# A change to a kernel

A Trainium2 kernel in Tile for eight cores. Each change is traced through the code before it is run; then its result is given, and at the end why.

## The reference

~~~python
import jax, jax.numpy as jnp
from jax import lax
import numpy as np
D_MODEL = 1024
BATCH = 1
SEQ = 512
DEPTH = 2
N_MIXERS = 2
ATTN_PAIRS = ((128, 1), (512, 4), (2048, 16))
N_ATTN_GROUPS = len(ATTN_PAIRS)
HEADS_PER_GROUP = 8
HEAD_DIM = D_MODEL // HEADS_PER_GROUP
ATTN_WIDTH = HEADS_PER_GROUP * HEAD_DIM
QKV_WIDTH = N_ATTN_GROUPS * 3 * ATTN_WIDTH
N_ALIBI_HEADS = N_ATTN_GROUPS * HEADS_PER_GROUP
Q_BLOCK = 128
POOL_WINDOWS = (2, 4, 8, 16)
POOL_GROUPS = len(POOL_WINDOWS)
POOL_GROUP_DIM = D_MODEL // POOL_GROUPS
D_FF = ((8 * D_MODEL + 3 * 256 - 1) // (3 * 256)) * 256
N_ATTN_LAYERS = (DEPTH + 1) // 2
N_POOL_LAYERS = DEPTH // 2
RMS_EPS = 1e-6
kernel_name = "dilated_attn_pool_hybrid_trunk"
def rmsnorm(x, g):
    xf = x.astype(jnp.float32)
    y = xf * lax.rsqrt(jnp.mean(xf * xf, axis=-1, keepdims=True) + RMS_EPS)
    return (y * g.astype(jnp.float32)).astype(x.dtype)
def alibi_slopes():
    n = N_ALIBI_HEADS
    return jnp.exp2(-8.0 * jnp.arange(1, n + 1, dtype=jnp.float32) / n)
def dilated_window_attention(q, k, v, window, dil, slopes):
    B, S, H, D = q.shape
    L = S // dil
    w_sub = window // dil
    nb = -(-L // Q_BLOCK)
    Lp = nb * Q_BLOCK
    pad = Lp - L
    Bd = B * dil
    def fold(a):
        return a.reshape(B, L, dil, H, D).transpose(0, 2, 1, 3, 4).reshape(Bd, L, H, D)
    def band(a):
        a = jnp.pad(a, ((0, 0), (Q_BLOCK, pad), (0, 0), (0, 0))).reshape(Bd, nb + 1, Q_BLOCK, H, D)
        return jnp.concatenate([a[:, :-1], a[:, 1:]], axis=2)
    qb = jnp.pad(fold(q), ((0, 0), (0, pad), (0, 0), (0, 0))).reshape(Bd, nb, Q_BLOCK, H, D)
    kb = band(fold(k))
    vb = band(fold(v))
    s = jnp.einsum('bnqhd,bnkhd->bnhqk', qb, kb) * (D ** -0.5)
    qi = jnp.arange(Q_BLOCK)[:, None]
    ki = jnp.arange(2 * Q_BLOCK)[None, :]
    delta = Q_BLOCK + qi - ki
    blk = jnp.arange(nb)[:, None, None]
    key_idx = blk * Q_BLOCK + ki[None] - Q_BLOCK
    valid = (delta >= 0)[None] & (delta <= w_sub)[None] & (key_idx >= 0)
    bias = -slopes[:, None, None] * (delta * dil).astype(jnp.float32)[None]
    s = s + bias[None, None]
    s = jnp.where(valid[None, :, None], s, -jnp.inf)
    m = jnp.max(s, axis=-1, keepdims=True)
    p = jnp.exp(s - m)
    den = jnp.sum(p, axis=-1, keepdims=True)
    o = jnp.einsum('bnhqk,bnkhd->bnqhd', p / den, vb)
    lse = (m + jnp.log(den))[..., 0].transpose(0, 1, 3, 2)
    o = o.reshape(Bd, Lp, H, D)[:, :L]
    o = o.reshape(B, dil, L, H, D).transpose(0, 2, 1, 3, 4).reshape(B, S, H, D)
    lse = lse.reshape(Bd, Lp, H)[:, :L]
    lse = lse.reshape(B, dil, L, H).transpose(0, 2, 1, 3).reshape(B, S, H)
    return o, lse
def dilated_attention_mixer(h, w_qkv, w_out):
    B, S, _ = h.shape
    qkv = (h @ w_qkv).astype(jnp.float32).reshape(B, S, N_ATTN_GROUPS, 3, HEADS_PER_GROUP, HEAD_DIM)
    slopes = alibi_slopes().reshape(N_ATTN_GROUPS, HEADS_PER_GROUP)
    outs, lses = [], []
    for g, (window, dil) in enumerate(ATTN_PAIRS):
        o, lse = dilated_window_attention(qkv[:, :, g, 0], qkv[:, :, g, 1], qkv[:, :, g, 2], window, dil, slopes[g])
        outs.append(o)
        lses.append(lse)
    o = jnp.stack(outs, axis=0)
    wts = jax.nn.softmax(jnp.stack(lses, axis=0), axis=0)
    o = jnp.sum(wts[..., None] * o, axis=0).reshape(B, S, ATTN_WIDTH)
    return o.astype(h.dtype) @ w_out
def trailing_mean(u, w):
    B, S, C = u.shape
    c = jnp.cumsum(u, axis=1)
    shifted = jnp.concatenate([jnp.zeros((B, w, C), u.dtype), c[:, :S - w]], axis=1)
    count = jnp.minimum(jnp.arange(1, S + 1), w).astype(jnp.float32)[None, :, None]
    return (c - shifted) / count
def pooling_mixer(h, w_in, w_group, scale):
    B, S, _ = h.shape
    u = (h @ w_in).astype(jnp.float32).reshape(B, S, POOL_GROUPS, POOL_GROUP_DIM)
    ys = [trailing_mean(u[:, :, g], w) - u[:, :, g] for g, w in enumerate(POOL_WINDOWS)]
    y = jnp.stack(ys, axis=2)
    y = jnp.einsum('bsgc,gcd->bsgd', y, w_group.astype(jnp.float32)).reshape(B, S, D_MODEL)
    return (y * scale.astype(jnp.float32)).astype(h.dtype)
def swiglu_ffn(h, w_gate_up, w_down):
    gu = h @ w_gate_up
    gate, up = gu[..., :D_FF], gu[..., D_FF:]
    return (jax.nn.silu(gate) * up) @ w_down
def setup_float32(seed: int = 0) -> dict:
    key = jax.random.key(0)
    ks = jax.random.split(key, 13)
    f32 = jnp.float32
    nA, nP = N_ATTN_LAYERS, N_POOL_LAYERS
    return {
        "x": jax.random.normal(ks[0], (BATCH, SEQ, D_MODEL), f32),
        "attn_norm": 1.0 + 0.02 * jax.random.normal(ks[1], (nA, D_MODEL), f32),
        "w_qkv": jax.random.normal(ks[2], (nA, D_MODEL, QKV_WIDTH), f32) * D_MODEL ** -0.5,
        "w_attn_out": jax.random.normal(ks[3], (nA, ATTN_WIDTH, D_MODEL), f32) * ATTN_WIDTH ** -0.5,
        "pool_norm": 1.0 + 0.02 * jax.random.normal(ks[4], (nP, D_MODEL), f32),
        "w_pool_in": jax.random.normal(ks[5], (nP, D_MODEL, D_MODEL), f32) * D_MODEL ** -0.5,
        "w_pool_group": jax.random.normal(ks[6], (nP, POOL_GROUPS, POOL_GROUP_DIM, POOL_GROUP_DIM), f32) * POOL_GROUP_DIM ** -0.5,
        "pool_scale": 0.5 + 0.1 * jax.random.normal(ks[7], (nP, D_MODEL), f32),
        "ffn_norm": 1.0 + 0.02 * jax.random.normal(ks[8], (DEPTH, D_MODEL), f32),
        "w_ffn_gate_up": jax.random.normal(ks[9], (DEPTH, D_MODEL, 2 * D_FF), f32) * D_MODEL ** -0.5,
        "w_ffn_down": jax.random.normal(ks[10], (DEPTH, D_FF, D_MODEL), f32) * D_FF ** -0.5,
        "final_norm": 1.0 + 0.02 * jax.random.normal(ks[11], (D_MODEL,), f32),
    }
def reference_float32(x, attn_norm, w_qkv, w_attn_out, pool_norm, w_pool_in, w_pool_group, pool_scale,
              ffn_norm, w_ffn_gate_up, w_ffn_down, final_norm):
    for i in range(DEPTH):
        j = i // N_MIXERS
        if i % N_MIXERS == 0:
            x = x + dilated_attention_mixer(rmsnorm(x, attn_norm[j]), w_qkv[j], w_attn_out[j])
        else:
            x = x + pooling_mixer(rmsnorm(x, pool_norm[j]), w_pool_in[j], w_pool_group[j], pool_scale[j])
        x = x + swiglu_ffn(rmsnorm(x, ffn_norm[i]), w_ffn_gate_up[i], w_ffn_down[i])
    return rmsnorm(x, final_norm)
_drawn_inputs = setup_float32
def setup_float32(seed=0):
    import zlib
    import numpy as np
    out = dict(_drawn_inputs(seed))
    spreads = {}
    factors = {'attn_norm': 4.712, 'pool_norm': 7.691, 'ffn_norm': 2.917, 'final_norm': 2.83}
    for name, (base, spread) in spreads.items():
        noise = np.random.default_rng([zlib.crc32(name.encode()), seed]).standard_normal(out[name].shape)
        drawn = base * np.exp(spread * noise) if base else spread * noise
        out[name] = __import__('jax').numpy.asarray(drawn.astype(out[name].dtype))
    for name, factor in factors.items():
        out[name] = (out[name] * factor).astype(out[name].dtype)
    return out
def setup_inputs():
    return {k: jnp.asarray(v).astype(jnp.bfloat16) for k, v in setup_float32(0).items()}
def reference(**inputs):
    out = reference_float32(**{k: v.astype(jnp.float32) for k, v in inputs.items()})
    return jax.tree.map(lambda v: v.astype(jnp.bfloat16), out)
~~~

## The kernel

This version passes the check below. Parts that the changes do not touch are left out, as marked.

~~~python
import numpy as np
import ml_dtypes
import concourse.bass as bass
import concourse.tile as tile
from concourse import mybir
from concourse.masks import make_identity
BF = mybir.dt.bfloat16
F32 = mybir.dt.float32
F32R = mybir.dt.float32r
ALU = mybir.AluOpType
ACTF = mybir.ActivationFunctionType
AX = mybir.AxisListType
GROUP = [list(range(8))]
CORES = ("core_a", "core_b", "hbm")
EPS = 1e-6
ENG = mybir.EngineType
NEG = -1.0e30
def input_shard_spec():
    return {
        "w_attn_out": (None, None, CORES),
        "w_ffn_down": (None, None, CORES),
        "ffn_norm": (None, CORES),
        "pool_norm": (None, CORES),
        "pool_scale": (None, CORES),
    }
def _token_order():
    s = np.arange(128)
    return 4 * (s % 32) + s // 32
def _tables():
# ... lines 30 to 52 left out
    for core in range(8):
        w = (2, 4, 8, 16)[core // 2]
        for kind in range(3):
            off = 128 if kind == 2 else 0
            lag = off + q[None, :] - q[:, None]
            cnt = np.minimum(q + 1, w) if kind == 0 else np.full(128, w)
            mat = ((lag >= 0) & (lag < w)) / cnt[None, :].astype(np.float32)
            mat = mat - (lag == 0)
# ... lines 61 to 63 left out
def kernel(tc, ins, outs):
# ... lines 65 to 69 left out
    t_dist = nc.inline_tensor(dist_np, name="t_dist")
    t_band = nc.inline_tensor(band_np, name="t_band")
    x_d = ins["x"][0]
    out_d = outs[0][0]
    wq_d = ins["w_qkv"][0].rearrange("(k p) (b c) -> p k b c", p=128, b=9)
    wo_d = ins["w_attn_out"][0].rearrange("(k p) c -> p k c", p=128)
    wpi_d = ins["w_pool_in"][0].rearrange("(k p) c -> p k c", p=128)
    wpg_d = ins["w_pool_group"][0].rearrange("g (k p) c -> p g k c", p=128)
    wgu_d = [ins["w_ffn_gate_up"][l].rearrange("(k p) (u c) -> p k u c", p=128, u=2) for l in range(2)]
    wd_d = [ins["w_ffn_down"][l].rearrange("(r i) c -> i r c", r=8) for l in range(2)]
    J_SLOTS = (8, 8, 6)
    with ExitStack() as ctx:
        sb = ctx.enter_context(tc.sbuf_pool(name="sb", bufs=1))
        wk = ctx.enter_context(tc.sbuf_pool(name="wk", bufs=2))
        ps = ctx.enter_context(tc.psum_pool(name="ps", bufs=1))
        free_banks = list(range(8))
        held = {}
        def bank(shape, dtype=F32, hold=None):
            i = free_banks.pop(0)
            if hold is None:
                free_banks.append(i)
            else:
                held[hold] = i
            return ps.tile(shape, dtype, name="mm", tag=f"mm{i}", bufs=1)
        def let_go(key):
            if key in held:
                free_banks.append(held.pop(key))
        ident_b = sb.tile([128, 128], BF, name="ident_b")
        ident_r = sb.tile([128, 128], F32R, name="ident_r")
        ident_f = ident_r[:].bitcast(F32)
        ones_r = sb.tile([128, 128], F32R, name="ones_r")
        ones_b = sb.tile([128, 256], BF, name="ones_b")
        slp = sb.tile([128, 3], F32, name="slp")
        dist = sb.tile([128, 6, 128], BF, name="dist", tag="XD")
        bias = sb.tile([128, 2, 4, 128], F32, name="bias")
        band = sb.tile([128, 3, 128], BF, name="band")
        g_rows = sb.tile([8, 128], BF, name="g_rows")
        g_attn_f = sb.tile([128, 8], F32, name="g_attn_f")
        gv_b = sb.tile([128, 4], BF, name="gv_b")
        gv = sb.tile([128, 5], F32, name="gv")
        gfin = sb.tile([128, 128], BF, name="gfin")
        expo = sb.tile([128, 8], F32, name="expo")
        x_nat = [sb.tile([128, 1024], BF, name=f"x_nat{n}", tag=f"X{n}" if n else "weffx") for n in range(4)]
        x_own = sb.tile([128, 512], BF, name="x_own")
        wfp = [sb.tile([128, 2, 8, 128], F32R, name=f"wf{g}", tag=f"W{g}") for g in range(3)]
        wf = {3 * g + j: wfp[g][:, j] for g in range(3) for j in range(2)}
        wv = [sb.tile([128, 8, 128], BF, name=f"wv{g}") for g in range(3)]
        wo = sb.tile([128, 8, 128], BF, name="wo")
        wgu = [
            [sb.tile([128, 4, 2, 352], BF, name=f"wgu{l}{a}", tag=f"W{a}" if l else f"G{a}") for a in range(2)] for l in range(2)
        ]
        wd1p = sb.tile([128, 2, 8, 128], BF, name="wd1p", tag="W2")
        wd = [[sb.tile([128, 8, 128], BF, name=f"wd0{j}")[:] for j in range(3)]]
        wd.append([wd1p[:, 0], wd1p[:, 1], sb.tile([128, 8, 128], BF, name="wd12")[:]])
        wpi = [sb.tile([128, 4, 256], BF, name=f"wpi{a}", tag="XD" if a else "X1") for a in range(2)]
        wpg = sb.tile([128, 2, 128], BF, name="wpg")
        xT = [sb.tile([128, 8, 256], BF, name=f"xT{h}") for h in range(2)]
        xTf = [sb.tile([128, 8, 256], F32R, name=f"xTf{h}", tag=f"xTf{h}") for h in range(2)]
        late = [sb.tile([128, 2048], F32, name=f"late{l}", tag=f"xTf{l}") for l in range(2)]
        wgr = [late[l][:, 0:768].bitcast(BF).rearrange("p (k c) -> p k c", k=8) for l in range(2)]
        o_own = [sb.tile([128, 256], BF, name=f"o_own{h}") for h in range(2)]
        o_all = [sb.tile([128, 8, 256], BF, name=f"o_all{h}") for h in range(2)]
        res = [sb.tile([128, 512], F32R if s == 2 else F32, name=f"res{s}") for s in range(3)]
        x_own_g = late[0][:, 1280:1792]
        resg = [late[0][:, 768 + 128 * n : 896 + 128 * n] for n in range(4)]
        r32 = [sb.tile([128, 2], F32, name=f"r32{h}") for h in range(2)]
        xg0 = [sb.tile([128, 256], BF, name=f"xg0{h}") for h in range(2)]
        xg = {(s, n): sb.tile([128, 128], BF, name=f"xg{s}{n}", tag=f"xg{n}") for s in (1, 2) for n in range(4)}
        xa0 = [sb.tile([128, 8, 256], BF, name=f"xa0{h}") for h in range(2)]
        xa1 = [sb.tile([128, 8, 128], BF, name=f"xa1{n}") for n in range(4)]
        ssc = [[sb.tile([128, 2], F32, name=f"ssc{s}{h}") for h in range(2)] for s in range(3)]
        ssa = {(s, h): sb.tile([128, 9, 2], F32, name=f"ssa{s}{h}") for s in (0, 2) for h in range(2)}
        ssa1 = [sb.tile([128, 9], F32, name=f"ssa1{n}") for n in range(4)]
        hT = [[[sb.tile([128, 256], BF, name=f"hT{l}{h}{j}", tag=f"hT{h}{j}") for j in range(3)] for h in range(2)] for l in range(2)]
        hA = [[[sb.tile([128, 8, 256], BF, name=f"hA{h}{j}") for j in range(3)] for h in range(2)]]
        hA.append(hA[0])
        fin = [sb.tile([128, 65], F32, name=f"fin{n}") for n in range(4)]
        fina = [sb.tile([128, 9, 65], F32, name=f"fina{n}") for n in range(3)]
        fin3a = sb.tile([128, 8, 64], F32, name="fin3a")
        ss3 = sb.tile([128, 1], F32, name="ss3")
        ss3a = sb.tile([128, 9], F32, name="ss3a")
        shared = [t[:] for t in o_all]
        for h in range(2):
            shared += [xa0[h][:]] + [ssa[s, h][:, 0:8] for s in (0, 2)]
            shared += [hA[0][h][j][:] for j in range(3)]
        shared += [t[:, 0:8] for t in fina] + [fin3a[:], ss3a[:, 0:8]] + [t[:] for t in xa1] + [t[:, 0:8] for t in ssa1]
        n_sems = 2 + 10 + 8 + 6 + 5
        cc = ctx.enter_context(tc.collective(replica_groups=GROUP, shared_outs=shared, sems=n_sems))
        ctx.enter_context(tc.manual_schedule(engines={ENG.PE, ENG.Activation, ENG.DVE, ENG.Pool, ENG.SP}))
        sem_it = iter(cc.sems)
        pending = {}
        def gather(dst, src, group=None, last=True):
            sem, inc, dsts = pending.pop(group, None) or (next(sem_it), 0, [])
            inc += cc.remote_dma_broadcast_einops(dst, src, remote_sem=sem, repeat="R p f -> S p R f")
            dsts.append(dst)
            if last:
                cc.wait_inc(sem, inc, acquire=dsts)
            else:
                pending[group] = (sem, inc, dsts)
        sent = {}
        st = {}
        def load_x(n, eng):
            eng.dma_start(
                out=x_nat[n][:], in_=x_d[128 * n : 128 * n + 128, :].rearrange("(i c) d -> c i d", c=4)
            )
        def load_wq(b, parts=1):
            if b % 3 == 2:
                dst = wv[b // 3]
            else:
                dst = st[b] = wk.tile([128, 8, 128], BF, name="wst", tag="y", bufs=4)
            for i in range(parts):
                k = slice(8 // parts * i, 8 // parts * (i + 1))
                nc.sync.dma_start(out=dst[:, k, :], in_=wq_d[:, k, b, bass.ds(pid * 128, 128)])
        def conv(b, eng=None, lo=0, hi=8):
            copy = nc.scalar.copy if eng is nc.scalar else (eng or nc.gpsimd).tensor_copy
            copy(wf[b][:, lo:hi, :], st[b][:, lo:hi, :])
        def load_after(load, inst):
            tc.add_manual_dep(
                load.ins, inst.ins.name,
                mybir.DependencyInfo(mybir.DependencyClass.Sync, mybir.DependencyReason.DATA),
                reason="keeps the exchange ahead of the load",
            )
        def load_gu(l, u, a):
            return nc.sync.dma_start(
                out=wgu[l][a][:, :, u, :], in_=wgu_d[l][:, 4 * a : 4 * a + 4, u, bass.ds(pid * 352, 352)]
            )
        def load_down(l, j):
            if j < 2:
                return nc.sync.dma_start(out=wd[l][j], in_=wd_d[l][128 * j : 128 * j + 128])
            first = nc.sync.dma_start(out=wd[l][2][0:96, 0:6], in_=wd_d[l][256:352, 0:6])
            for r in range(2):
                nc.sync.dma_start(
                    out=wd[l][2][96:128, 3 * r : 3 * r + 3],
                    in_=wd_d[l][256:352, 6 + r].rearrange("(i p) c -> p i c", i=3),
                )
            return first
        def pack_rest(l, h):
            t = hA[l][h][2]
            for i in range(3):
                nc.vector.tensor_copy(t[96:128, i : i + 4 : 3], t[32 * i : 32 * i + 32, 6:8])
        for n in range(3):
            load_x(n, nc.sync)
        nc.scalar.dma_start(out=g_rows[:], in_=ins["attn_norm"][0].rearrange("(k p) -> k p", p=128))
        make_identity(nc, ident_b[:])
        load_x(3, nc.gpsimd)
        load_wq(0, 2)
        load_wq(1, 2)
        load_wq(3, 2)
        load_wq(4, 2)
        nc.vector.memset(ones_b[:], 1.0)
        nc.vector.tensor_copy(ones_r[:], ones_b[:, 0:128])
        nc.gpsimd.memset(expo[:], -0.5)
        for h in range(2):
            for s in (0, 2):
                nc.gpsimd.memset(ssa[s, h][:, 8, :], EPS)
        for n in range(4):
            nc.gpsimd.memset(ssa1[n][:, 8:9], EPS)
            nc.gpsimd.memset(ss3a[:, 8:9] if n == 3 else fina[n][:, 8, 64:65], EPS)
        nc.scalar.preload_act_table(ACTF.Exp)
        def warm(n):
            w = bank([128, 256])
            for _ in range(n):
                nc.tensor.matmul(w[:], lhsT=ones_b[:, 0:128], rhs=ones_b[:], start=True, stop=True)
        def rstd_cols(dst, sumsq, cols):
            nc.gpsimd.tensor_tensor(dst, sumsq, expo[:, 0:cols], ALU.pow)
        def rows_diag(rcol):
            dg = wk.tile([128, 2, 128], F32R, name="dg")
            for n in range(2):
                nc.vector.tensor_scalar(dg[:, n], ident_f, rcol[:, n : n + 1], None, ALU.mult)
            return dg
        def rows_mm(dst, dg):
            pr = bank([128, 256])
            nc.tensor.matmul(pr[:], lhsT=ones_r[:], rhs=dg[:].rearrange("p n t -> p (n t)"), start=True, stop=True)
            nc.scalar.copy(dst, pr[:])
        ss0 = sb.tile([128, 4], F32, name="ss0")
        r0 = sb.tile([128, 4], F32, name="r0")
        rb0 = [sb.tile([128, 256], F32, name=f"rb0{h}") for h in range(2)]
        def x_square(n):
            junk = xT[n // 2][:, 4 * (n % 2) : 4 * (n % 2) + 4, :].rearrange("p k t -> p (k t)")
            nc.scalar.activation(junk, x_nat[n][:], ACTF.Square, accum_out=ss0[:, n : n + 1])
        def x_transpose(n, k_act):
            h, lo = n // 2, 128 * (n % 2)
            pt = [bank([128, k_act, 128], BF), bank([128, 8 - k_act, 128], BF)]
            for k in range(8):
                dst = pt[0][:, k, :] if k < k_act else pt[1][:, k - k_act, :]
                nc.tensor.transpose(dst, x_nat[n][:, 128 * k : 128 * k + 128], ident_b[:])
            nc.vector.tensor_tensor(
                xTf[h][:, 0:k_act, lo : lo + 128], pt[0][:],
                g_attn_f[:, 0:k_act].unsqueeze(2).to_broadcast([128, k_act, 128]), ALU.mult,
            )
            for k in range(k_act, 8):
                nc.scalar.activation(
                    xTf[h][:, k, lo : lo + 128], pt[1][:, k - k_act, :], ACTF.Copy, scale=g_attn_f[:, k : k + 1]
                )
        def x_rstd(h):
            nc.vector.tensor_scalar(ss0[:, 2 * h : 2 * h + 2], ss0[:, 2 * h : 2 * h + 2], 1.0 / 1024, EPS, ALU.mult, ALU.add)
            rstd_cols(r0[:, 2 * h : 2 * h + 2], ss0[:, 2 * h : 2 * h + 2], 2)
        def x_cast(h, eng, ks):
            eng.tensor_tensor(
                xT[h][:, ks, :], xTf[h][:, ks, :].bitcast(F32),
                rb0[h][:].unsqueeze(1).to_broadcast([128, ks.stop - ks.start, 256]), ALU.mult,
            )
        qT = [[sb.tile([128, 256], F32R, name=f"qT{g}{h}") for h in range(2)] for g in range(3)]
        kT = [[sb.tile([128, 256], F32R, name=f"kT{g}{h}") for h in range(2)] for g in range(3)]
        v0 = [sb.tile([128, 2, 128], BF, name=f"v0{h}") for h in range(2)]
        v12 = [sb.tile([128, 4, 128], BF, name=f"v12{h}") for h in range(2)]
        def qk_mm(g, j, h, hold=None):
            acc = bank([128, 256], hold=hold)
            qk_part(acc, g, j, h, range(8))
            return acc
        def qk_part(acc, g, j, h, ks):
            w = wf[3 * g + j]
            for k in ks:
                nc.tensor.matmul(acc[:], lhsT=w[:, k, :], rhs=xTf[h][:, k, :], start=(k == 0), stop=(k == 7))
        def qk_evac(g, j, h, acc):
            if j == 0:
                nc.vector.scalar_tensor_tensor(qT[g][h][:], acc[:], 128.0 ** -0.5, rb0[h][:], ALU.mult, ALU.mult)
            else:
                nc.vector.tensor_tensor(kT[g][h][:], acc[:], rb0[h][:], ALU.mult)
        def qk(g, h):
            for j in range(2):
                qk_evac(g, j, h, qk_mm(g, j, h))
        def v_first(h):
            acc = bank([128, 2, 128])
            for n in range(2):
                for k in range(8):
                    nc.tensor.matmul(
                        acc[:, n, :], lhsT=xT[h][:, k, 128 * n : 128 * n + 128], rhs=wv[0][:, k, :],
                        start=(k == 0), stop=(k == 7),
                    )
            nc.scalar.copy(v0[h][:], acc[:])
        def v_rest_mm(h, acc, cs):
            for c in cs:
                for k in range(8):
                    for g in (1, 2):
                        for n in range(2):
                            at = 64 * (g - 1) + 32 * n
                            nc.tensor.matmul(
                                acc[at : at + 32, c, :], lhsT=xT[h][:, k, 128 * n + 32 * c : 128 * n + 32 * c + 32],
                                rhs=wv[g][:, k, :], start=(k == 0), stop=(k == 7), tile_position=(0, at),
                            )
        def v_rest_evac(h, acc):
            nc.vector.tensor_copy(v12[h][:], acc[:])
        def s_mm(n, gs=(0, 1, 2), s=None):
            h, lo = n // 2, 128 * (n % 2)
            first = {0: 2, 1: 1, 2: 0, 3: 0}[n]
            if s is None:
                s = bank([128, 4, 128], hold=("s", n))
            q0 = qT[0][h][:, lo : lo + 128]
            if 0 in gs and n % 2 == 1:
                nc.tensor.matmul(s[:, 1:3, :].rearrange("p a b -> p (a b)"), lhsT=q0, rhs=kT[0][h][:], start=True, stop=True)
            elif 0 in gs:
                if n == 2:
                    nc.tensor.matmul(s[:, 1, :], lhsT=q0, rhs=kT[0][0][:, 128:256], start=True, stop=True)
                nc.tensor.matmul(s[:, 2, :], lhsT=q0, rhs=kT[0][h][:, lo : lo + 128], start=True, stop=True)
            for g in gs:
                for slot, kh in ((3, h), (0, 0)):
                    if g == 0 or (slot == 0 and first > 0):
                        continue
                    for c in range(4):
                        keys = kT[g][kh][:].rearrange("p (n c i) -> p n c i", n=2, c=4)[:, :, c, :]
                        nc.tensor.matmul(
                            s[32 * c : 32 * c + 32, slot, 64 * (g - 1) : 64 * g],
                            lhsT=qT[g][h][:, lo + 32 * c : lo + 32 * c + 32], rhs=keys, start=True, stop=True,
                            tile_position=(0, 32 * c),
                        )
# ... lines 336 to 338 left out
        def s_exp(n, s, sl):
            sneg = wk.tile([128, 4, 128], F32, name="sneg", tag="y", bufs=4)
            nmax = wk.tile([128, 1], F32, name="nmax")
            den = wk.tile([128, 1], F32, name="den")
            prob = wk.tile([128, 4, 128], BF, name="prob")
            nc.vector.tensor_tensor(sneg[:, sl, :], s[:, sl, :], bias[:, n % 2, sl, :], ALU.add)
            nc.vector.tensor_reduce(nmax[:], sneg[:, sl, :], AX.XY, ALU.max, negate=True)
            nc.scalar.activation(prob[:, sl, :], sneg[:, sl, :], ACTF.Exp, bias=nmax[:], accum_out=den[:])
            return prob, den, sl
        def s_norm(prob, den, sl):
            nc.vector.reciprocal(den[:], den[:])
            nc.vector.tensor_scalar(prob[:, sl, :], prob[:, sl, :], den[:], None, ALU.mult)
        def p_transpose(prob, den, sl):
            pt = bank([128, 4, 128], BF)
            pT = wk.tile([128, 4, 128], BF, name="pT")
            for t in range(sl.start, 4):
                nc.tensor.transpose(pt[:, t, :], prob[:, t, :], ident_b[:])
            nc.scalar.copy(pT[:, sl, :], pt[:, sl, :])
            return pT
        def pv_mm(n, o, pT, first):
            h, lo = n // 2, 128 * (n % 2)
            ops = [(o[:, lo : lo + 128], v0[h][:, n % 2, :], pT[:, 2, :])]
            if first <= 1:
                ops.append((o[:, lo : lo + 128], v0[(n - 1) // 2][:, (n - 1) % 2, :], pT[:, 1, :]))
            for slot, kh in ((3, h), (0, 0)):
                if slot == 0 and first > 0:
                    continue
                for c in range(4):
                    at = lo + 32 * c
                    ops.append((o[:, at : at + 32], v12[kh][:, c, :], pT[:, slot, 32 * c : 32 * c + 32]))
            for i, (dst, l, r) in enumerate(ops):
                nc.tensor.matmul(dst, lhsT=l, rhs=r, start=(i == 0), stop=(i == len(ops) - 1), skip_group_check=True)
        rcol = {(s, h): sb.tile([128, 2], F32, name=f"rcol{s}{h}") for s in (0, 2) for h in range(2)}
        rcol1 = [sb.tile([128, 1], F32, name=f"rcol1{n}") for n in range(4)]
        rrow = {
            (s, h): sb.tile([128, 256], F32, name=f"rrow{s}{h}", tag=f"rrow{h}") for s in (0, 2) for h in range(2)
        }
        def cols(n):
            return slice(128 * n, 128 * n + 128)
        def half(n):
            return slice(128 * (n % 2), 128 * (n % 2) + 128)
        def publish_attn(h, acc):
            at = slice(256 * h, 256 * h + 256)
            sent[0, h] = nc.vector.scalar_tensor_tensor(xg0[h][:], acc[:], gv[:, 0:1], x_own_g[:, at], ALU.mult, ALU.add)
            gather(xa0[h][:], xg0[h][:])
            x_new = res[0][:, at]
            nc.vector.tensor_tensor(x_new, acc[:], x_own[:, at], ALU.add)
            sq = wk.tile([128, 256], BF, name="sq")
            nc.scalar.activation(sq[:], x_new, ACTF.Square)
            return sq
        def publish_ffn(n, acc, mid=()):
            x_new = res[1][:, cols(n)]
            t = wk.tile([128, 256], F32, name="gn")[:, 0:128]
            nc.vector.tensor_tensor(t, acc[:], rrow[0, n // 2][:, half(n)], ALU.mult)
            nc.vector.tensor_tensor(x_new, t, res[0][:, cols(n)], ALU.add)
            for f in mid:
                f()
            nc.vector.tensor_scalar(xg[1, n][:], x_new, gv[:, 1:2], None, ALU.mult)
            sq = xT[1][:, n, 0:128]
            nc.scalar.activation(sq, x_new, ACTF.Square)
            gather(xa1[n][:], xg[1, n][:])
            return sq
        def gain_residual(n):
            nc.gpsimd.tensor_scalar(resg[n], res[1][:, cols(n)], gv[:, 2:3], None, ALU.mult)
        def publish_pool(n, acc):
            x_new = res[2][:, cols(n)]
            sent[2, n] = nc.vector.scalar_tensor_tensor(xg[2, n][:], acc[:], gv[:, 4:5], resg[n], ALU.mult, ALU.add)
            gather(xa0[n // 2][:, :, half(n)], xg[2, n][:])
            nc.vector.scalar_tensor_tensor(x_new, acc[:], gv[:, 3:4], res[1][:, cols(n)], ALU.mult, ALU.add)
            sq2[n] = xT[1][:, n, 128:256]
            return lambda: nc.scalar.activation(sq2[n], x_new.bitcast(F32), ACTF.Square)
        def send_ss(s, h, sqs):
            pc = bank([128, 2])
            for n in range(2):
                nc.tensor.matmul(pc[:, n : n + 1], lhsT=sqs[n], rhs=ones_b[:, 0:1], start=True, stop=True)
            sent["ss", s, h] = nc.scalar.activation(ssc[s][h][:], pc[:], ACTF.Copy, scale=1.0 / 1024)
            gather(ssa[s, h][:, 0:8], ssc[s][h][:])
        def send_ss1(n, sq):
            pc = bank([128, 1])
            nc.tensor.matmul(pc[:], lhsT=sq, rhs=ones_b[:, 0:1], start=True, stop=True)
            dst = ssc[1][n // 2][:, n % 2 : n % 2 + 1]
            nc.scalar.activation(dst, pc[:], ACTF.Copy, scale=1.0 / 1024)
            gather(ssa1[n][:, 0:8].unsqueeze(2), dst)
        def stats(s, h):
            tot = wk.tile([128, 2], F32, name="tot")
            nc.vector.tensor_reduce(tot[:], ssa[s, h][:].rearrange("p r n -> p n r"), AX.X, ALU.add)
            rstd_cols(rcol[s, h][:], tot[:], 2)
        def stats1(n):
            tot = wk.tile([128, 1], F32, name="tot1")
            nc.vector.tensor_reduce(tot[:], ssa1[n][:], AX.X, ALU.add)
            rstd_cols(rcol1[n][:], tot[:], 1)
        def w_out(h):
            acc = bank([128, 256])
            for k in range(8):
                nc.tensor.matmul(acc[:], lhsT=wo[:, k, :], rhs=o_all[h][:, k, :], start=(k == 0), stop=(k == 7))
            return acc
        def gu_part(p, l, h, u, j, ks=range(8), sl=slice(0, 256)):
            for k in ks:
                nc.tensor.matmul(
                    p[:, sl], lhsT=wgu[l][k // 4][:, k % 4, u, 128 * j : 128 * j + 128], rhs=xa0[h][:, k, sl],
                    start=(k == 0), stop=(k == 7),
                )
        def copy_rest(l, a):
            ks = slice(4 * a, 4 * a + 4)
            for u in range(2):
                nc.gpsimd.tensor_copy(wgr[l][:, ks, 64 * u : 64 * u + 64], wgu[l][a][:, :, u, 256:320])
                nc.gpsimd.tensor_copy(wgr[l][:, ks, 128 + 32 * u : 160 + 32 * u], wgu[l][a][:, :, u, 320:352])
        def gu_five(l, h, mid=(), at=4):
            p = bank([128, 256], hold=(l, h, 5))
            for k in range(8):
                nc.tensor.matmul(
                    p[:], lhsT=wgr[l][:, k, 0:128], rhs=xa0[h][:, k, :], start=(k == 0), stop=(k == 7)
                )
                if k == at - 1:
                    for f in mid:
                        f()
            return p
        def gu_six(l):
            p = bank([128, 256], hold=(l, 6))
            for k in range(8):
                for h in range(2):
                    nc.tensor.matmul(
                        p[64 * h : 64 * h + 64], lhsT=wgr[l][:, k, 128:192], rhs=xa0[h][:, k, :],
                        start=(k == 0), stop=(k == 7), tile_position=(0, 64 * h),
                    )
            return p
        def gu_rest_gate(l, h, p, lo, n):
            sg = wk.tile([128, 256], F32, name="sg", bufs=3)
            gn = wk.tile([128, 256], F32, name="gn")
            at = slice(lo, lo + n)
            nc.vector.tensor_tensor(gn[at], p[at], rrow[2 * l, h][at], ALU.mult)
            nc.scalar.activation(sg[at], gn[at], ACTF.Silu)
            return sg
        def gu_rest_up(l, h, p, sg, lo, n, row):
            at = slice(lo, lo + n)
            sent[l, h, 2] = nc.vector.tensor_tensor(hT[l][h][2][row : row + n], p[lo + n : lo + 2 * n], sg[at], ALU.mult)
        def five_gate(l, h, p):
            return gu_rest_gate(l, h, p, 0, 64)
        def five_up(l, h, p, sg):
            gu_rest_up(l, h, p, sg, 0, 64, 0)
            let_go((l, h, 5))
        def six_gate(l, h, p):
            return gu_rest_gate(l, h, p, 64 * h, 32)
        def six_up(l, h, p, sg):
            gu_rest_up(l, h, p, sg, 64 * h, 32, 64)
            if h == 1:
                let_go((l, 6))
        def send_rest(l, h):
            gather(hA[l][h][2][0:96], hT[l][h][2][0:96], ("h", l, h))
        def gu_mm(l, h, u, j, mid=(), at=4):
            p = bank([128, 256], hold=(l, h, u, j))
            gu_part(p, l, h, u, j, range(at))
            for f in mid:
                f()
            gu_part(p, l, h, u, j, range(at, 8))
            return p
        def gu_gate(l, h, j, pg):
            gn = wk.tile([128, 256], F32, name="gn")
            sg = wk.tile([128, 256], F32, name="sg", bufs=3)
            nc.vector.tensor_tensor(gn[:], pg[:], rrow[2 * l, h][:], ALU.mult)
            let_go((l, h, 0, j))
            nc.scalar.activation(sg[:], gn[:], ACTF.Silu)
            return sg
        def gu_up(l, h, j, sg, pu):
            sent[l, h, j] = nc.vector.tensor_tensor(hT[l][h][j][:], pu[:], sg[:], ALU.mult)
            let_go((l, h, 1, j))
            if h == 0 or j == 0:
                gather(hA[l][h][j][:], hT[l][h][j][:], ("h", l, h), False)
            else:
                gather(hA[l][h][j][:], hT[l][h][j][:])
        def down_part(acc, n, lo, hi):
            i = 0
            for j in (0, 2, 1) if n > 1 else (0, 1, 2):
                for k in range(J_SLOTS[j]):
                    if lo <= i < hi:
                        nc.tensor.matmul(
                            acc[:], lhsT=wd[0][j][:, k, :], rhs=hA[0][n // 2][j][:, k, half(n)],
                            start=(i == 0), stop=(i == 21),
                        )
                    i += 1
        def down(n, mid=(), at=14):
            acc = bank([128, 128])
            down_part(acc, n, 0, at)
            for f in mid:
                f()
            down_part(acc, n, at, 22)
            return acc
        weff = sb.tile([128, 8, 128], BF, name="weff", tag="weffx")
        wpT = [sb.tile([128, 1024], BF, name=f"wpT{c}", tag=f"X{2 + c}") for c in range(2)]
        def fold_transpose(a):
            pt = bank([128, 2, 512], BF)
            for c in range(2):
                for k in range(4):
                    nc.tensor.transpose(
                        pt[:, c, 128 * k : 128 * k + 128], wpi[a][:, k, 128 * c : 128 * c + 128], ident_b[:]
                    )
            def copies():
                for c in range(2):
                    nc.scalar.copy(wpT[c][:, 512 * a : 512 * a + 512], pt[:, c])
            return copies
        def fold_mm(a):
            acc = bank([128, 4, 128])
            for k in range(4):
                for c in range(2):
                    kk = 4 * a + k
                    nc.tensor.matmul(acc[:, k, :], lhsT=wpT[c][:, 128 * kk : 128 * kk + 128], rhs=wpg[:, c, :], start=(c == 0), stop=(c == 1))
            nc.scalar.copy(weff[:, 4 * a : 4 * a + 4, :], acc[:])
        vp = [sb.tile([128, 128], BF, name=f"vp{n}") for n in range(4)]
        def pool_in(n):
            acc = bank([128, 128])
            for k in range(8):
                nc.tensor.matmul(acc[:], lhsT=xa1[n][:, k, :], rhs=weff[:, k, :], start=(k == 0), stop=(k == 7))
            return acc
        def pool_scaled(n, acc):
            if n % 2 == 0:
                nc.vector.tensor_scalar(vp[n][:], acc[:], rcol1[n][:], None, ALU.mult)
            else:
                nc.scalar.activation(vp[n][:], acc[:], ACTF.Copy, scale=rcol1[n][:])
        def pool_band(n):
            acc = bank([128, 128])
            nc.tensor.matmul(acc[:], lhsT=vp[n][:], rhs=band[:, 0 if n == 0 else 1, :], start=True, stop=(n == 0))
            if n > 0:
                nc.tensor.matmul(acc[:], lhsT=vp[n - 1][:], rhs=band[:, 2, :], start=False, stop=True)
            return acc
        def down_last(n, first=lambda: None):
            h, lo = n // 2, 128 * (n % 2)
            acc = bank([128, 128])
            nc.tensor.matmul(acc[:], lhsT=res[2][:, 128 * n : 128 * n + 128], rhs=ident_r[:], start=True, stop=False)
            i = 0
            for j in (0, 2, 1) if h else (0, 1, 2):
                for k in range(J_SLOTS[j]):
                    nc.tensor.matmul(acc[:], lhsT=hA[1][h][j][:, k, lo : lo + 128], rhs=wd[1][j][:, k, :], start=False, stop=(i == 21))
                    i += 1
            junk = wk.tile([128, 128], BF, name="junk2")
            def square(dst):
                nc.scalar.activation(junk[:], acc[:], ACTF.Square, scale=r32[h][:, n % 2 : n % 2 + 1], accum_out=dst)
            def scaled(dst):
                sent["scaled"] = nc.vector.scalar_tensor_tensor(
                    dst.bitcast(BF), acc[:], rcol[2, h][:, n % 2 : n % 2 + 1], gfin[:], ALU.mult, ALU.mult
                )
            if n == 3:
# ... lines 580 to 582 left out
                gather(ss3a[:, 0:8].unsqueeze(2), ss3[:])
            else:
                square(fin[n][:, 64:65])
                first()
                scaled(fin[n][:, 0:64])
                gather(fina[n][:, 0:8, 0:65], fin[n][:, 0:65])
        def final_in(n):
            return fin3a[:].bitcast(BF) if n == 3 else fina[n][:, 0:8, 0:64].bitcast(BF)
        rfin = [sb.tile([128, 1], F32, name=f"rfin{n}") for n in range(4)]
        def final_sum(n):
            tot = wk.tile([128, 1], F32, name="ftot")
            nc.vector.tensor_reduce(tot[:], ss3a[:] if n == 3 else fina[n][:, :, 64], AX.X, ALU.add)
            return lambda: nc.scalar.activation(rfin[n][:], tot[:], ACTF.Abs_reciprocal_sqrt)
        def final_rstd(n):
            final_sum(n)()
        def store_y(n, y):
            rows = out_d[128 * n : 128 * n + 128, :].rearrange("(i c) d -> c i d", c=4)
            store = nc.sync.dma_start(out=rows, in_=y[:].rearrange("p r f -> p (r f)"))
            if n == 0:
                load_after(store, sent["scaled"])
        def finish(n):
            y = wk.tile([128, 8, 128], BF, name="y", tag="y", bufs=4)
            nc.vector.tensor_scalar(y[:], final_in(n), rfin[n][:], None, ALU.mult)
            return y
        grp = pid // 2
        load_wq(6, 2)
        load_wq(7, 2)
        nc.sync.dma_start(out=slp[:], in_=t_sl[bass.ds(pid, 1), :, :].squeeze(0))
        nc.sync.dma_start(out=dist[:].rearrange("p b c -> p (b c)"), in_=t_dist[:, :])
        load_wq(2)
        load_wq(5)
        load_wq(8)
        for i, nm in enumerate((("ffn_norm", 0), ("pool_norm", 0), ("ffn_norm", 1), ("pool_scale", 0))):
            nc.sync.dma_start(out=gv_b[:, i : i + 1], in_=ins[nm[0]][nm[1]].rearrange("(p o) -> p o", o=1))
        nc.sync.dma_start(out=wo[:], in_=wo_d)
        for a in range(2):
            for u in range(2):
                load_gu(0, u, a)
        load_down(0, 2)
        warm(11)
        pg8 = bank([128, 8], BF)
        nc.tensor.transpose(pg8[:], g_rows[:], ident_b[0:8, 0:8])
        nc.vector.tensor_copy(g_attn_f[:], pg8[:])
        nc.vector.tensor_copy(ident_r[:], ident_b[:])
        x_square(0)
        x_transpose(0, 5)
        x_transpose(1, 5)
        x_transpose(2, 5)
        x_transpose(3, 5)
        x_square(1)
        pxo = bank([128, 4, 128], BF)
        for n in range(4):
            nc.tensor.transpose(pxo[:, n, :], x_nat[n][:, bass.ds(pid * 128, 128)], ident_b[:])
        nc.scalar.copy(x_own[:].rearrange("p (n t) -> p n t", n=4), pxo[:])
        x_square(2)
        x_square(3)
        conv(0, None, 0, 2)
        conv(0, None, 2, 4)
        conv(0, nc.vector, 4, 6)
        conv(0, nc.vector, 6, 8)
        nc.vector.tensor_scalar(ss0[:, 0:2], ss0[:, 0:2], 1.0 / 1024, EPS, ALU.mult, ALU.add)
        a0 = bank([128, 256])
        b0 = bank([128, 256], hold="b0")
        for k in (0, 4):
            qk_part(a0, 0, 0, 0, range(k, k + 4))
            qk_part(b0, 0, 0, 1, range(k, k + 4))
        for k in (0, 4):
            conv(1, None, k, k + 2)
            conv(1, nc.vector, k + 2, k + 4)
        rstd_cols(r0[:, 0:2], ss0[:, 0:2], 2)
        dg = rows_diag(r0[:, 0:2])
        a1 = qk_mm(0, 1, 0)
        conv(3, None, 0, 4)
        conv(3, nc.vector, 4, 8)
        conv(4, nc.vector, 0, 4)
        conv(4, None, 4, 8)
        b1 = qk_mm(0, 1, 1, "b1")
        rows_mm(rb0[0][:], dg)
        qk_evac(0, 0, 0, a0)
        qk_evac(0, 1, 0, a1)
        x_rstd(1)
        x_cast(0, nc.gpsimd, slice(0, 6))
        x_cast(0, nc.vector, slice(6, 8))
        dg = rows_diag(r0[:, 2:4])
        qk(1, 0)
        conv(6, nc.scalar)
        b2 = qk_mm(1, 0, 1, "b2")
        rows_mm(rb0[1][:], dg)
        b3 = qk_mm(1, 1, 1)
        qk_evac(0, 0, 1, b0)
        qk_evac(0, 1, 1, b1)
        qk_evac(1, 0, 1, b2)
        for b in ("b0", "b1", "b2"):
            let_go(b)
        conv(7, nc.scalar)
        nc.vector.tensor_scalar(bias[:, :, 1:3, :], dist[:, 0:2, :].unsqueeze(1).to_broadcast([128, 2, 2, 128]), slp[:, 0:1], None, ALU.mult)
        for v in range(2):
            nc.gpsimd.tensor_scalar(bias[:, v, 0:4:3, 0:64], dist[:, 2 + 2 * v : 4 + 2 * v, 0:64], slp[:, 1:2], None, ALU.mult)
            nc.gpsimd.tensor_scalar(bias[:, v, 0:4:3, 64:128], dist[:, 2 + 2 * v : 4 + 2 * v, 64:128], slp[:, 2:3], None, ALU.mult)
        qk_evac(1, 1, 1, b3)
        qk(2, 0)
        x_cast(1, nc.gpsimd, slice(0, 8))
        v_first(0)
        s0 = s_mm(0)
        s1 = s_mm(1)
        p0 = s_exp(0, *s0)
        p1 = s_exp(1, *s1)
        s_norm(*p0)
        s_norm(*p1)
        nc.vector.tensor_copy(gv[:, 0:4], gv_b[:])
        nc.vector.tensor_tensor(gv[:, 4:5], gv[:, 2:3], gv[:, 3:4], ALU.mult)
        acc = bank([128, 4, 128])
        v_rest_mm(0, acc, range(4))
        v_rest_evac(0, acc)
        qk_evac(2, 0, 1, qk_mm(2, 0, 1))
        t0 = p_transpose(*p0)
        t1 = p_transpose(*p1)
        k2 = bank([128, 256], hold="k2")
        qk_part(k2, 2, 1, 1, range(6))
        o = bank([128, 256])
        pv_mm(0, o, t0, 2)
        pv_mm(1, o, t1, 1)
        qk_part(k2, 2, 1, 1, range(6, 8))
        qk_evac(2, 1, 1, k2)
        let_go("k2")
        done_a = nc.scalar.copy(o_own[0][:], o[:])
        gather(o_all[0][:], o_own[0][:])
        load_after(load_down(0, 0), done_a)
        def load_wpi(a):
            return nc.sync.dma_start(out=wpi[a][:], in_=wpi_d[:, 4 * a : 4 * a + 4, bass.ds(grp * 256, 256)])
        load_wpi(0)
        for a in range(2):
            copy_rest(0, a)
        nc.scalar.activation(x_own_g, x_own[:], ACTF.Copy, scale=gv[:, 0:1])
        s2 = s_mm(2, (0, 1))
        s3 = s_mm(3, (0, 1))
        s_mm(2, (2,), s2[0])
        s_mm(3, (2,), s3[0])
        p2 = s_exp(2, *s2)
# ... lines 722 to 743 left out
        pv_mm(3, o, t3, 0)
        done_b = nc.scalar.copy(o_own[1][:], o[:])
        fold_copy()
        nc.scalar.preload_act_table(ACTF.Silu)
# ... lines 748 to 752 left out
        def rows_prep(s, h):
            hold[s, h] = rows_diag(rcol[s, h])
        def rows_put(s, h):
            rows_mm(rrow[s, h][:], hold[s, h])
        def unscale_prep(h):
            inv = wk.tile([128, 2], F32, name="inv")
            dg = wk.tile([128, 2, 128], F32R, name="dg")
            nc.vector.reciprocal(inv[:], rcol[2, h][:])
            for n in range(2):
                nc.scalar.activation(dg[:, n], ident_f, ACTF.Copy, scale=inv[:, n : n + 1])
            nc.gpsimd.tensor_scalar(r32[h][:], rcol[2, h][:], 1.0 / 32, None, ALU.mult)
            hold["inv", h] = dg
        def unscale(h):
            x_old = res[2][:, 256 * h : 256 * h + 256]
            pr = bank([128, 256])
            nc.tensor.matmul(
                pr[:], lhsT=ones_r[:], rhs=hold["inv", h][:].rearrange("p n t -> p (n t)"), start=True, stop=True
            )
            nc.vector.tensor_tensor(x_old, x_old.bitcast(F32), pr[:], ALU.mult)
# ... lines 772 to 782 left out
        def five_mid():
            send_ss(0, 1, [sq1[:, 0:128], sq1[:, 128:256]])
            sg1 = gu_gate(0, 0, 1, g1)
            fold_copy()
            gu_up(0, 0, 0, sg0, u0)
            gu_up(0, 0, 1, sg1, u1)
# ... lines 789 to 823 left out
        def d1_mid():
            pin = pool_in(0)
            stats1(0)
            pool_scaled(0, pin)
# ... lines 828 to 830 left out
        def d2_mid():
            send_ss1(1, sq[1])
            publish_pool(0, pool_band(0))()
            gain_residual(1)
        acc = down(2, [d2_mid], 20)
        sq.append(publish_ffn(2, acc, [lambda: stats1(1)]))
        def d3_mid():
            pin = pool_in(1)
            send_ss1(2, sq[2])
            pool_scaled(1, pin)
            gain_residual(2)
# ... lines 842 to 876 left out
        def ss_mid():
            send_ss(2, 1, sq2[2:4])
            load_after(load_down(1, 0), sent["ss", 2, 1])
# ... lines 880 to 926 left out
~~~

## The check

Each version is built for the chip and then run in the instruction-level simulator with its race detector on. The run must end, and the outputs must be finite and agree with the reference within bounds. A version can fail by a data race, a semaphore race, a deadlock, NaN or inf, wrong values, a read of memory that it has not written, or a refusal by the build. The simulator fills memory that was never written with NaN and refuses most reads of bytes that still belong to an earlier tile. Tile gives a tile its slot at its first write; tiles of one tag take their slots in the order in which the code first writes them, while other ready work may be reordered; a deadlock over slots is found when the kernel is built.

## Change 1, to the kernel above

~~~diff
--- before.py
+++ after.py
@@ -111,7 +111,7 @@
         expo = sb.tile([128, 8], F32, name="expo")
         x_nat = [sb.tile([128, 1024], BF, name=f"x_nat{n}", tag=f"X{n}" if n else "weffx") for n in range(4)]
         x_own = sb.tile([128, 512], BF, name="x_own")
-        wfp = [sb.tile([128, 2, 8, 128], F32R, name=f"wf{g}", tag=f"W{g}") for g in range(3)]
+        wfp = [sb.tile([128, 2, 8, 128], BF, name=f"wf{g}", tag=f"W{g}") for g in range(3)]
         wf = {3 * g + j: wfp[g][:, j] for g in range(3) for j in range(2)}
         wv = [sb.tile([128, 8, 128], BF, name=f"wv{g}") for g in range(3)]
         wo = sb.tile([128, 8, 128], BF, name="wo")
@@ -124,7 +124,7 @@
         wpi = [sb.tile([128, 4, 256], BF, name=f"wpi{a}", tag="XD" if a else "X1") for a in range(2)]
         wpg = sb.tile([128, 2, 128], BF, name="wpg")
         xT = [sb.tile([128, 8, 256], BF, name=f"xT{h}") for h in range(2)]
-        xTf = [sb.tile([128, 8, 256], F32R, name=f"xTf{h}", tag=f"xTf{h}") for h in range(2)]
+        xTf = [sb.tile([128, 2, 8, 256], BF, name=f"xTf{h}", tag=f"xTf{h}")[:, 0] for h in range(2)]
         late = [sb.tile([128, 2048], F32, name=f"late{l}", tag=f"xTf{l}") for l in range(2)]
         wgr = [late[l][:, 0:768].bitcast(BF).rearrange("p (k c) -> p k c", k=8) for l in range(2)]
         o_own = [sb.tile([128, 256], BF, name=f"o_own{h}") for h in range(2)]
@@ -176,13 +176,10 @@
             if b % 3 == 2:
                 dst = wv[b // 3]
             else:
-                dst = st[b] = wk.tile([128, 8, 128], BF, name="wst", tag="y", bufs=4)
+                dst = wf[b]
             for i in range(parts):
                 k = slice(8 // parts * i, 8 // parts * (i + 1))
                 nc.sync.dma_start(out=dst[:, k, :], in_=wq_d[:, k, b, bass.ds(pid * 128, 128)])
-        def conv(b, eng=None, lo=0, hi=8):
-            copy = nc.scalar.copy if eng is nc.scalar else (eng or nc.gpsimd).tensor_copy
-            copy(wf[b][:, lo:hi, :], st[b][:, lo:hi, :])
         def load_after(load, inst):
             tc.add_manual_dep(
                 load.ins, inst.ins.name,
@@ -266,11 +263,11 @@
             rstd_cols(r0[:, 2 * h : 2 * h + 2], ss0[:, 2 * h : 2 * h + 2], 2)
         def x_cast(h, eng, ks):
             eng.tensor_tensor(
-                xT[h][:, ks, :], xTf[h][:, ks, :].bitcast(F32),
+                xT[h][:, ks, :], xTf[h][:, ks, :],
                 rb0[h][:].unsqueeze(1).to_broadcast([128, ks.stop - ks.start, 256]), ALU.mult,
             )
-        qT = [[sb.tile([128, 256], F32R, name=f"qT{g}{h}") for h in range(2)] for g in range(3)]
-        kT = [[sb.tile([128, 256], F32R, name=f"kT{g}{h}") for h in range(2)] for g in range(3)]
+        qT = [[sb.tile([128, 256], BF, name=f"qT{g}{h}") for h in range(2)] for g in range(3)]
+        kT = [[sb.tile([128, 256], BF, name=f"kT{g}{h}") for h in range(2)] for g in range(3)]
         v0 = [sb.tile([128, 2, 128], BF, name=f"v0{h}") for h in range(2)]
         v12 = [sb.tile([128, 4, 128], BF, name=f"v12{h}") for h in range(2)]
         def qk_mm(g, j, h, hold=None):
@@ -636,26 +633,15 @@
         nc.scalar.copy(x_own[:].rearrange("p (n t) -> p n t", n=4), pxo[:])
         x_square(2)
         x_square(3)
-        conv(0, None, 0, 2)
-        conv(0, None, 2, 4)
-        conv(0, nc.vector, 4, 6)
-        conv(0, nc.vector, 6, 8)
         nc.vector.tensor_scalar(ss0[:, 0:2], ss0[:, 0:2], 1.0 / 1024, EPS, ALU.mult, ALU.add)
         a0 = bank([128, 256])
         b0 = bank([128, 256], hold="b0")
         for k in (0, 4):
             qk_part(a0, 0, 0, 0, range(k, k + 4))
             qk_part(b0, 0, 0, 1, range(k, k + 4))
-        for k in (0, 4):
-            conv(1, None, k, k + 2)
-            conv(1, nc.vector, k + 2, k + 4)
         rstd_cols(r0[:, 0:2], ss0[:, 0:2], 2)
         dg = rows_diag(r0[:, 0:2])
         a1 = qk_mm(0, 1, 0)
-        conv(3, None, 0, 4)
-        conv(3, nc.vector, 4, 8)
-        conv(4, nc.vector, 0, 4)
-        conv(4, None, 4, 8)
         b1 = qk_mm(0, 1, 1, "b1")
         rows_mm(rb0[0][:], dg)
         qk_evac(0, 0, 0, a0)
@@ -665,7 +651,6 @@
         x_cast(0, nc.vector, slice(6, 8))
         dg = rows_diag(r0[:, 2:4])
         qk(1, 0)
-        conv(6, nc.scalar)
         b2 = qk_mm(1, 0, 1, "b2")
         rows_mm(rb0[1][:], dg)
         b3 = qk_mm(1, 1, 1)
@@ -674,7 +659,6 @@
         qk_evac(1, 0, 1, b2)
         for b in ("b0", "b1", "b2"):
             let_go(b)
-        conv(7, nc.scalar)
         nc.vector.tensor_scalar(bias[:, :, 1:3, :], dist[:, 0:2, :].unsqueeze(1).to_broadcast([128, 2, 2, 128]), slp[:, 0:1], None, ALU.mult)
         for v in range(2):
             nc.gpsimd.tensor_scalar(bias[:, v, 0:4:3, 0:64], dist[:, 2 + 2 * v : 4 + 2 * v, 0:64], slp[:, 1:2], None, ALU.mult)
~~~

### Trace

1. Hunks in order.
 - `wfp` goes from F32R to BF: 8192 to 4096 bytes per partition, tags W0 to W2.
 - `xTf` becomes the first half of a [128, 2, 8, 256] BF tile, tags xTf0 and xTf1.
 - `load_wq` writes `wf[b]` directly by DMA; the `wst` tiles (tag y) and `conv` go.
 - `x_cast` drops its bitcast.
 - `qT` and `kT` become BF.
 - The calls `conv(0..)`, `conv(1..)`, `conv(3)`, `conv(4)`, `conv(6)` and `conv(7)` go.

 No collective semaphore and no PSUM bank request is touched: `bank` is called in the same order.

2. Slots. Is any tag too small? W0 and W1 also hold `wgu1a`, 4·2·352·2 = 5632 bytes, and W2 holds `wd1p`, 2·8·128·2 = 4096 bytes. The slot is the maximum, so W0 and W1 shrink to 5632 and W2 to 4096. xTf is 2·8·256·2 = 8192 bytes, equal to `late` at 2048·4 = 8192. Tag y keeps `sneg` and `y` at 2048 bytes each. Space falls, so a space refusal does not arise.

3. Shapes. `xTf[h]` is now an access pattern, `[:, 0]` of a 4-D tile, giving [128, 8, 256] at the first 4096 bytes. Its users index `xTf[h][:, 0:k_act, lo : lo + 128]`, `xTf[h][:, k, lo : lo + 128]`, `xTf[h][:, k, :]` and `xTf[h][:, ks, :]`, all three-index forms. `wf[b]` is `wfp[g][:, j]`, [128, 8, 128], and `dst[:, k, :]` fits it. The unused half of xTf is never read under that name, so no NaN comes from it.

4. Who writes `wf` before it is read? For b = 0 with two parts, k = 0:4 and 4:8 arrive by `nc.sync.dma_start(out=dst[:, k, :], ...)`; `wq_d` is bf16, so this is no cast on a HWDGE queue, which the Trainium skill reserves for GpSimd. b = 1, 3, 4 are loaded in the prologue, and 6 and 7 after `grp = pid // 2`. Every printed `qk_mm` uses g in 0..2 and j in 0..1, that is b = 0, 1, 3, 4, 6, 7. All six are written in code order before their matmuls. The dependency is DMA to PE instead of DMA to converter to PE, tracked on the same tile by Tile.

5. Does removing `conv` drop a wait that something else needed? Its waits guarded the `wst` slots and the `wf` tiles; `wst` no longer exists. The next tag-y tile is `sneg` in `s_exp`, four slots, now first writer. The W tags still pass from `wfp` to `wgu[1]` and `wd1p` after the last `qk` matmul reads. Six weight loads are no longer held back by four `wst` slots, so no new slot cycle appears. No manual dependency names a conv instruction: `load_after` is printed with `done_a`, `sent["ss", 2, 1]` and `sent["scaled"]`.

6. Operand legality. Every changed matmul must have both sides alike. `qk_part`: lhsT `w[:, k, :]` BF, rhs xTf BF. `s_mm`: q0 BF with kT BF, and the tile_position form takes `qT` and `keys`, both BF. The output banks are F32. `rows_mm` keeps `ones_r` and `dg`, both F32R, untouched. In `x_transpose`, VectorE reads PSUM BF and an F32 gain and writes SBUF BF; ScalarE does the same with a pointer scale. `x_cast` on GpSimd takes BF and F32 SBUF inputs; the skill says the ordinary elementwise path computes in fp32, and there is no PSUM operand. No refusal is seen.

7. Accumulation bits. `qk_part(a0...)` and `qk_part(b0...)` interleave k = 0..3 then 4..7 in two different banks, each with one start at k = 0 and stop at k = 7. `k2` splits at 6 in a held bank. None changes with the dtype.

8. Rewriting of the xTf slot. `late[0]` takes it for `copy_rest(0, a)` and `x_own_g`, after the last xTf[0] readers, `qk(2, 0)` and the x_cast calls for h = 0. `late` writes cover bytes in both halves; Tile releases the whole slot after all accessors of the old tile. No race follows. Parts of `s_mm` and later lines are left out; the names printed do not show another reader.

9. Values: what does F32R carry that BF does not? `wf` came from BF, so its rounding adds nothing. `xTf` is x times the gain, a product of two bf16 values, now rounded to 8 significant bits. `qT` and `kT` are fp32 sums, now rounded likewise. Relative rms error per rounding is about 0.0017.

10. Is that small in the scores? `attn_norm` is scaled by 4.712, and w_qkv has std 1024^-0.5, so q and k have std near 4.7. The score q·k/sqrt(128) then has std near 22. Four roundings (x on each side, q, k) give 22·0.0017·2 ≈ 0.075 rms error in a score, before the exponent. Over many thousands of scores, errors of 0.3 occur.

11. Does the softmax hide it? With spread 22 over a hundred or so keys, the gap from the top to the second score is typically about 7, so most rows are near one-hot and insensitive. For gap density near 1/7, the rms of p(1-p) is about sqrt(1/84) ≈ 0.11. The difference of two score errors is about 0.106, and two values differ by about 1.4 times their std, so the attention output errs by about 0.11·0.106·1.4 ≈ 1.6 % rms, concentrated in near-tie rows where single rows reach several per cent. The cross-group merge, taken here as one softmax over the three groups, has the same sensitivity.

12. Does a later line shrink it? v has std near 4.7 while x has std 1, so attention dominates the residual after `publish_attn`; the final normalisation preserves the relative error, and two SwiGLU layers pass it on. The other bf16 roundings, `prob`, `v0`, `o_own`, `xg`, each cost about 0.2 % and average out, so the new error is several times the old one. The bound itself is not stated.

13. Weighing. Ordering, slots, sizes and operand rules close. The riskiest new access is the DMA into `wf[b]`, closed by `dst = wf[b]` writing the same tile that `qk_part` reads. What stays open is precision: scores with std 22 computed from bf16 q, k and x. The run should end finite; the likelier outcome is values beyond the bound, with a loose bound as the alternative.

Verdict before the run: it gives wrong values (chance of passing: 36 in 100).

### Result

The version gave wrong values.

~~~text
AssertionError: relative error 2.230545e-02 > 2e-2
assert 0.022305453231708332 < 0.02
~~~

## Trying a fix

Steps 9 to 12 found it: the relative error 2.230545e-02 over the 2e-2 bound is the bf16 rounding ahead of the softmax. The `qT` and `kT` lines give two of step 10's four roundings; F32R on both removes them and leaves the direct weight loads.

~~~diff
--- before.py
+++ after.py
@@ -267,6 +267,6 @@
                 rb0[h][:].unsqueeze(1).to_broadcast([128, ks.stop - ks.start, 256]), ALU.mult,
             )
-        qT = [[sb.tile([128, 256], BF, name=f"qT{g}{h}") for h in range(2)] for g in range(3)]
-        kT = [[sb.tile([128, 256], BF, name=f"kT{g}{h}") for h in range(2)] for g in range(3)]
+        qT = [[sb.tile([128, 256], F32R, name=f"qT{g}{h}") for h in range(2)] for g in range(3)]
+        kT = [[sb.tile([128, 256], F32R, name=f"kT{g}{h}") for h in range(2)] for g in range(3)]
         v0 = [sb.tile([128, 2, 128], BF, name=f"v0{h}") for h in range(2)]
         v12 = [sb.tile([128, 4, 128], BF, name=f"v12{h}") for h in range(2)]
~~~

Halving the added variance needs an earlier error below about 1.74e-2 to reach 2e-2, and that error is unknown. Both sides of each `s_mm` matmul stay alike, in F32R. The twelve tiles grow by 6144 bytes per partition in all, less than the 9216 freed in W0 to W2. The x-times-gain rounding in `xTf` remains and is the main risk. A pass is likelier than not. Chance of passing: 72 in 100.

The patched version was refused by the build.

~~~text
(Matmult: I-550)Source Kernel "test_kernel:timed_kernel"File "kernel.py",line 328 [INTERNAL_ERROR] [NCC_IXCG864] ISA check failed - Please open a support ticket at https:/issues/new. You may also be able to obtain more information using the 'XLA_IR_DEBUG' and 'XLA_HLO_DEBUG' environment variables.
~~~

### A second try, on top of the first

The run shows nothing against the precision cause; the first patch fell short at the build. Line 328, counted from the hunk heads, is the `nc.tensor.matmul(` with `tile_position=(0, 32 * c)` in `s_mm`, and the F32R `qT` and `kT` restored there are the only operands changed since a version that built. The message names no field. The first kernel built the same form, so moved SBUF slots likely play a part. This repair supplies the precision with bf16 operands only. Each value becomes a bf16 head plus a bf16 remainder: two products replace one in `qk_part`, three in `s_mm`. `xTf` keeps its remainder in the unused half of its tile, covering step 10's other roundings.

~~~diff
--- before.py
+++ after.py
@@ -125,5 +125,7 @@
         wpg = sb.tile([128, 2, 128], BF, name="wpg")
         xT = [sb.tile([128, 8, 256], BF, name=f"xT{h}") for h in range(2)]
-        xTf = [sb.tile([128, 2, 8, 256], BF, name=f"xTf{h}", tag=f"xTf{h}")[:, 0] for h in range(2)]
+        xTw = [sb.tile([128, 2, 8, 256], BF, name=f"xTf{h}", tag=f"xTf{h}") for h in range(2)]
+        xTf = [t[:, 0] for t in xTw]
+        xTl = [t[:, 1] for t in xTw]
         late = [sb.tile([128, 2048], F32, name=f"late{l}", tag=f"xTf{l}") for l in range(2)]
         wgr = [late[l][:, 0:768].bitcast(BF).rearrange("p (k c) -> p k c", k=8) for l in range(2)]
@@ -259,4 +261,9 @@
                     xTf[h][:, k, lo : lo + 128], pt[1][:, k - k_act, :], ACTF.Copy, scale=g_attn_f[:, k : k + 1]
                 )
+            nc.vector.tensor_scalar(xTl[h][:, :, lo : lo + 128], xTf[h][:, :, lo : lo + 128], -1.0, None, ALU.mult)
+            for k in range(8):
+                src = pt[0][:, k, :] if k < k_act else pt[1][:, k - k_act, :]
+                rem = xTl[h][:, k, lo : lo + 128]
+                nc.vector.scalar_tensor_tensor(rem, src, g_attn_f[:, k : k + 1], rem, ALU.mult, ALU.add)
         def x_rstd(h):
             nc.vector.tensor_scalar(ss0[:, 2 * h : 2 * h + 2], ss0[:, 2 * h : 2 * h + 2], 1.0 / 1024, EPS, ALU.mult, ALU.add)
@@ -267,6 +274,8 @@
                 rb0[h][:].unsqueeze(1).to_broadcast([128, ks.stop - ks.start, 256]), ALU.mult,
             )
-        qT = [[sb.tile([128, 256], F32R, name=f"qT{g}{h}") for h in range(2)] for g in range(3)]
-        kT = [[sb.tile([128, 256], F32R, name=f"kT{g}{h}") for h in range(2)] for g in range(3)]
+        qT = [[sb.tile([128, 256], BF, name=f"qT{g}{h}") for h in range(2)] for g in range(3)]
+        kT = [[sb.tile([128, 256], BF, name=f"kT{g}{h}") for h in range(2)] for g in range(3)]
+        qTl = [[sb.tile([128, 256], BF, name=f"qTl{g}{h}") for h in range(2)] for g in range(3)]
+        kTl = [[sb.tile([128, 256], BF, name=f"kTl{g}{h}") for h in range(2)] for g in range(3)]
         v0 = [sb.tile([128, 2, 128], BF, name=f"v0{h}") for h in range(2)]
         v12 = [sb.tile([128, 4, 128], BF, name=f"v12{h}") for h in range(2)]
@@ -278,10 +287,15 @@
             w = wf[3 * g + j]
             for k in ks:
-                nc.tensor.matmul(acc[:], lhsT=w[:, k, :], rhs=xTf[h][:, k, :], start=(k == 0), stop=(k == 7))
+                nc.tensor.matmul(acc[:], lhsT=w[:, k, :], rhs=xTf[h][:, k, :], start=(k == 0), stop=False)
+                nc.tensor.matmul(acc[:], lhsT=w[:, k, :], rhs=xTl[h][:, k, :], start=False, stop=(k == 7))
         def qk_evac(g, j, h, acc):
+            full = wk.tile([128, 256], F32, name="qkf")
+            head, rem = (kT[g][h], kTl[g][h]) if j else (qT[g][h], qTl[g][h])
             if j == 0:
-                nc.vector.scalar_tensor_tensor(qT[g][h][:], acc[:], 128.0 ** -0.5, rb0[h][:], ALU.mult, ALU.mult)
+                nc.vector.scalar_tensor_tensor(full[:], acc[:], 128.0 ** -0.5, rb0[h][:], ALU.mult, ALU.mult)
             else:
-                nc.vector.tensor_tensor(kT[g][h][:], acc[:], rb0[h][:], ALU.mult)
+                nc.vector.tensor_tensor(full[:], acc[:], rb0[h][:], ALU.mult)
+            nc.vector.tensor_copy(head[:], full[:])
+            nc.vector.scalar_tensor_tensor(rem[:], head[:], -1.0, full[:], ALU.mult, ALU.add)
         def qk(g, h):
             for j in range(2):
@@ -308,4 +322,8 @@
         def v_rest_evac(h, acc):
             nc.vector.tensor_copy(v12[h][:], acc[:])
+        def s_acc(dst, g, h, kh, at, keys, **kw):
+            pairs = ((qT[g][h], kT[g][kh]), (qTl[g][h], kT[g][kh]), (qT[g][h], kTl[g][kh]))
+            for i, (q, kt) in enumerate(pairs):
+                nc.tensor.matmul(dst, lhsT=q[:, at], rhs=keys(kt), start=(i == 0), stop=(i == 2), **kw)
         def s_mm(n, gs=(0, 1, 2), s=None):
             h, lo = n // 2, 128 * (n % 2)
@@ -313,11 +331,11 @@
             if s is None:
                 s = bank([128, 4, 128], hold=("s", n))
-            q0 = qT[0][h][:, lo : lo + 128]
+            own = slice(lo, lo + 128)
             if 0 in gs and n % 2 == 1:
-                nc.tensor.matmul(s[:, 1:3, :].rearrange("p a b -> p (a b)"), lhsT=q0, rhs=kT[0][h][:], start=True, stop=True)
+                s_acc(s[:, 1:3, :].rearrange("p a b -> p (a b)"), 0, h, h, own, lambda t: t[:])
             elif 0 in gs:
                 if n == 2:
-                    nc.tensor.matmul(s[:, 1, :], lhsT=q0, rhs=kT[0][0][:, 128:256], start=True, stop=True)
-                nc.tensor.matmul(s[:, 2, :], lhsT=q0, rhs=kT[0][h][:, lo : lo + 128], start=True, stop=True)
+                    s_acc(s[:, 1, :], 0, h, 0, own, lambda t: t[:, 128:256])
+                s_acc(s[:, 2, :], 0, h, h, own, lambda t: t[:, own])
             for g in gs:
                 for slot, kh in ((3, h), (0, 0)):
@@ -325,8 +343,8 @@
                         continue
                     for c in range(4):
-                        keys = kT[g][kh][:].rearrange("p (n c i) -> p n c i", n=2, c=4)[:, :, c, :]
-                        nc.tensor.matmul(
+                        s_acc(
                             s[32 * c : 32 * c + 32, slot, 64 * (g - 1) : 64 * g],
-                            lhsT=qT[g][h][:, lo + 32 * c : lo + 32 * c + 32], rhs=keys, start=True, stop=True,
+                            g, h, kh, slice(lo + 32 * c, lo + 32 * c + 32),
+                            lambda t: t[:].rearrange("p (n c i) -> p n c i", n=2, c=4)[:, :, c, :],
                             tile_position=(0, 32 * c),
                         )
~~~

All changed matmuls are bf16 on both sides, in shapes that change 1 already built. Head plus remainder holds about 16 bits, so all four roundings nearly vanish. Each start and its additions stay consecutive on one region, or in one bank of their own in `qk_part`. Twelve more tiles take 6144 bytes and `qkf` 2048, under the 9216 freed. Risks are a left-out reader and errors from roundings outside the scores; both look small. Chance of passing: 85 in 100.

The patched version passed the check.

The pass, not run on a chip, confirms that bf16 operands fit once the remainders are kept; q and k remainders and the `xTl` remainders were not tested alone. It cures the fault and keeps the direct weight loads. It gives up single products: two in `qk_part`, three in `s_mm`, plus more vector work. `x_cast` still reads only `xTf`, so v keeps its second rounding. "moved SBUF slots likely play a part" stays a guess.

## Why change 1 failed

The rule that decides is the bound of the check; the lost bits come from the change's own dtypes. Before it, F32R in `xTf`, `qT` and `kT` carried the products and sums to the scores unrounded to bf16; `wf` never needed it for precision, since `wq_d` is bf16. A chip would likewise store bf16 in these tiles, so the harm is in the numbers.

The first try's refusal is a separate fault: the build rejected the F32R matmul with a tile position at that line, and the bf16 form builds. The message gives no rule for it. The first kernel built the same matmul with F32R operands, so the dtype and the tile position alone do not explain the refusal, and its cause stays open.

The trace in hindsight. The forecast was right, for the right cause. Steps 9 to 11 decided it: bf16 roundings magnified by scores of std about 22. The 1.6 % of step 11 is a rough estimate of the attention output alone; the measured total is 2.23 %, old error included, and the old error is not printed.

Steps 9 to 12 leave out that `x_cast` also carries the `xTf` rounding into `xT`, and so into v. The patched version keeps that rounding and passes, so it does not break the bound on its own.

The message settles the open bound of step 12, 2e-2. Step 8 touched left-out lines; steps 11 and 12 rested on estimates. The claim of step 12 that the new error is several times the old one is not borne out by any printed number.

To carry over. When operands before a softmax go from F32R to bf16, work out the score's spread from the input scales, and count each rounding separately: here the gained activations, q and k in bf16 together broke the bound, and bf16 remainders beside them kept it.
